# A change to a kernel

A Trainium2 kernel in Tile for eight cores. Each change is traced through the code before it is run; then its result is given, and at the end why.

## The inputs

From the reference program:

~~~python
D_MODEL = 1024
BATCH = 1
SEQ = 512
DEPTH = 2
N_EVEN = (DEPTH + 1) // 2
N_ODD = DEPTH // 2
EPS = 1e-6
N_MOD = 6
ATTN_WIDTH = D_MODEL // 2
HEAD_DIM = 64
N_HEADS = ATTN_WIDTH // HEAD_DIM
Q_PER_KV = 4
N_KV_HEADS = N_HEADS // Q_PER_KV
KV_WIDTH = N_KV_HEADS * HEAD_DIM
WINDOW = 128
BLOCK = 128
CONV_WIDTH = D_MODEL - ATTN_WIDTH
CONV_K = 3
IN_WIDTH = ATTN_WIDTH + 2 * KV_WIDTH + 3 * CONV_WIDTH
SPLITS = (ATTN_WIDTH,
          ATTN_WIDTH + KV_WIDTH,
          ATTN_WIDTH + 2 * KV_WIDTH,
          ATTN_WIDTH + 2 * KV_WIDTH + CONV_WIDTH,
          ATTN_WIDTH + 2 * KV_WIDTH + 2 * CONV_WIDTH)
MIX_OUT_WIDTH = ATTN_WIDTH + CONV_WIDTH
POOL_SIZES = (2, 4, 8, 16)
N_POOL_GROUPS = len(POOL_SIZES)
POOL_GROUP = D_MODEL // N_POOL_GROUPS
N_EXPERTS = 16
N_EXPERT_GROUPS = 4
EXPERTS_PER_GROUP = N_EXPERTS // N_EXPERT_GROUPS
TOP_K = 2
EXPERT_FF = 256
kernel_name = "hybrid_swa_conv_pool_grouped_moe_adaln"
_drawn_inputs = setup_float32
def setup_float32(seed: int = 0) -> dict:
    key = jax.random.key(0)
    ks = jax.random.split(key, 20)
    f32 = jnp.float32
    nrm = lambda k, shape, sc: jax.random.normal(k, shape, f32) * sc
    return {
        "x": nrm(ks[0], (BATCH, SEQ, D_MODEL), 1.0),
        "c": nrm(ks[1], (BATCH, D_MODEL), 1.0),
        "w_ada": nrm(ks[2], (DEPTH, D_MODEL, N_MOD * D_MODEL), 0.5 * D_MODEL ** -0.5),
        "b_ada": nrm(ks[3], (DEPTH, N_MOD * D_MODEL), 0.02),
        "norm_mix": 1.0 + nrm(ks[4], (DEPTH, D_MODEL), 0.05),
        "norm_ffn": 1.0 + nrm(ks[5], (DEPTH, D_MODEL), 0.05),
        "w_in": nrm(ks[6], (N_EVEN, D_MODEL, IN_WIDTH), D_MODEL ** -0.5),
        "w_out": nrm(ks[7], (N_EVEN, MIX_OUT_WIDTH, D_MODEL), MIX_OUT_WIDTH ** -0.5),
        "sinks": nrm(ks[8], (N_EVEN, N_HEADS), 0.5),
        "conv_w": nrm(ks[9], (N_EVEN, CONV_K, CONV_WIDTH), CONV_K ** -0.5),
        "w_pool": nrm(ks[10], (N_ODD, N_POOL_GROUPS, POOL_GROUP, POOL_GROUP), POOL_GROUP ** -0.5),
        "pool_scale": 1.0 + nrm(ks[11], (N_ODD, D_MODEL), 0.1),
        "w_router": nrm(ks[12], (D_MODEL, N_EXPERTS), D_MODEL ** -0.5),
        "b_router": nrm(ks[13], (N_EXPERTS,), 0.01),
        "w_gate": nrm(ks[14], (DEPTH, N_EXPERTS, D_MODEL, EXPERT_FF), D_MODEL ** -0.5),
        "w_up": nrm(ks[15], (DEPTH, N_EXPERTS, D_MODEL, EXPERT_FF), D_MODEL ** -0.5),
        "w_down": nrm(ks[16], (DEPTH, N_EXPERTS, EXPERT_FF, D_MODEL), EXPERT_FF ** -0.5),
        "norm_final": 1.0 + nrm(ks[17], (D_MODEL,), 0.05),
    }
def setup_float32(seed=0):
    import zlib
    import numpy as np
    out = dict(_drawn_inputs(seed))
    spreads = {}
    factors = {'sinks': 3.131}
    for name, (base, spread) in spreads.items():
        noise = np.random.default_rng([zlib.crc32(name.encode()), seed]).standard_normal(out[name].shape)
        drawn = base * np.exp(spread * noise) if base else spread * noise
        out[name] = __import__('jax').numpy.asarray(drawn.astype(out[name].dtype))
    for name, factor in factors.items():
        out[name] = (out[name] * factor).astype(out[name].dtype)
    return out
def setup_inputs():
    return {k: jnp.asarray(v).astype(jnp.bfloat16) for k, v in setup_float32(0).items()}
~~~

## The kernel

This version passes the check below. Parts that the changes do not touch are left out, as marked.

~~~python
from contextlib import ExitStack
import ml_dtypes
import numpy as np
import concourse.bass as bass
from concourse import mybir
BF = mybir.dt.bfloat16
F32 = mybir.dt.float32
I32 = mybir.dt.int32
U32 = mybir.dt.uint32
ALU = mybir.AluOpType
ACTF = mybir.ActivationFunctionType
X = mybir.AxisListType.X
GROUPS = [list(range(8))]
ALL8 = ("core_a", "core_b", "hbm")
EPS = 1e-6
NEG = -1.0e30
CAP = 32
SHARED = {"wada0": "s_wada", "wada1": "s_wada", "x": "s_x", "ysend": "s_x", "uT": "s_ut", "htok": "s_ut", "ht2": "s_ut",
          "hid": "s_hid", "cu": "s_cu", "xh": "s_cu", "h2": "s_cgs", "h3": "s_h3x", "hn": "s_hn", "win": "s_win", "wins": "s_wins", "junk0": "s_wins", "junk1": "s_hid", "gb": "s_gb",
          "h1": "s_h1", "h4": "s_h1", "xoT": "s_h3x", "h1sq": "s_sq", "h2sq": "s_sq", "h3sq": "s_sq",
          "h1b": "s_hb", "h2b": "s_hb", "h3b": "s_hb", "cgs": "s_cgs"}
def _order(tc, a, b, sync):
    cls = mybir.DependencyClass.Sync if sync else mybir.DependencyClass.NoSync
    tc.add_manual_dep(a.ins, b.ins.name, mybir.DependencyInfo(cls, mybir.DependencyReason.DATA), reason="order")
class _InOrder:
    def __init__(self, tc, engine):
        self.tc, self.engine, self.last = tc, engine, None
    def __getattr__(self, name):
        call = getattr(self.engine, name)
        def run(*args, **kw):
            inst = call(*args, **kw)
            if self.last is not None:
                _order(self.tc, inst, self.last, False)
            self.last = inst
            return inst
        return run
def input_shard_spec():
    return {
        "c": (None, ALL8),
        "w_ada": (None, ALL8, None),
        "w_gate": (None, ALL8, None, None),
        "w_up": (None, ALL8, None, None),
        "w_down": (None, ALL8, None, None),
    }
def _tables():
# ... lines 46 to 51 left out
    slot = (np.arange(4)[:, None] * 64 + np.arange(32)[None, :]).astype(np.float64)
    t["iotap"] = np.tile(slot.reshape(-1), (128, 1))
    p2 = np.zeros((2, 4, 2, 16))
    for b in range(2):
        p2[b] = slot[:, None, 16 * b:16 * b + 16]
    t["iotap2"] = np.tile(p2.reshape(-1), (128, 1))
    t["iota4"] = np.tile(np.arange(4), (128, 1))
    t["iota64"] = np.tile(np.arange(4) * 64, (128, 1))
# ... lines 60 to 63 left out
    t["mlt"] = np.tile(mlt.reshape(-1), (128, 1))
# ... lines 65 to 74 left out
def _attn_bias():
    i = np.arange(128)[:, None]
    j = np.arange(256)[None, :]
    dist = i + 128 - j
    ok = (dist >= 0) & (dist < 128)
    out = np.zeros((8, 128, 256), np.float32)
    for h in range(8):
        out[h] = np.where(ok, dist * 2.0 ** (-(h + 1.0)), -NEG)
    return out.reshape(8 * 128, 256)
# ... lines 84 to 99 left out
def kernel(tc, ins, outs):
    nc = tc.nc
    G, SP = nc.gpsimd, nc.sync
    T, V, S = _InOrder(tc, nc.tensor), _InOrder(tc, nc.vector), _InOrder(tc, nc.scalar)
    GO = _InOrder(tc, nc.gpsimd)
    out = outs[0]
    with tc.sbuf_pool(name="sb", bufs=1) as sb, tc.sbuf_pool(name="wk", bufs=2) as wk, \
            tc.psum_pool(name="pb", bufs=5) as pb, tc.psum_pool(name="pm", bufs=3) as pm, ExitStack() as stack:
        uid = [0]
        def st(shape, dt, name):
            uid[0] += 1
            tag = SHARED.get(name, "%s_%d" % (name, uid[0]))
            return sb.tile(shape, dt, name="%s_%d" % (name, uid[0]), tag=tag)
        def big(shape, dt=F32):
            return pb.tile(shape, dt, name="big", tag="big")
        def small(shape, dt=F32):
            return pm.tile(shape, dt, name="small", tag="small")
        def after(a, b, sync=True):
            _order(tc, a, b, sync)
        queue = []
        def load(depth=3, gate=None, **kw):
            d = SP.dma_start(**kw)
            if queue:
                after(d, queue[-1], sync=False)
            if depth and len(queue) >= depth:
                after(d, queue[-depth])
            if gate is not None:
                after(d, gate)
            if depth:
                queue.append(d)
            return d
        ada_in = [st([128, 8, n], F32, "adaall") for n in (16, 32, 48)]
# ... lines 132 to 139 left out
        free_sems = list(cc.sems)
        def send(dst, src, **pattern):
            sem = free_sems.pop(0)
            inc = cc.remote_dma_broadcast_einops(dst, src, remote_sem=sem, **pattern)
            cc.wait_inc(sem, inc, acquire=[dst])
# ... lines 145 to 149 left out
        S.dma_start(out=c_sb[:], in_=ins["c"][0, :].rearrange("(p o) -> p o", o=1))
        S.dma_start(out=ident_t[:], in_=ctab_d[:, 0:128])
        x_sb = st([128, 4, 1024], BF, "x")
        wada0 = st([128, 6144], BF, "wada0")
        def ldx(i):
            load(20, out=x_sb[:, i, :], in_=ins["x"][0, i * 128:(i + 1) * 128, :])
        def ldada0(i, **kw):
            load(out=wada0[:, i * 1024:(i + 1) * 1024], in_=ins["w_ada"][0, :, i * 1024:(i + 1) * 1024], **kw)
# ... lines 158 to 163 left out
        onesc = onesc_t[:]
        cu = st([128, 514], BF, "cu")
        V.memset(cu[:], 0.0)
        convw = st([128, 3], BF, "convw")
        V.memset(convw[:], 0.0)
        gs8s, gpays = [], []
        for l in range(2):
            g8 = st([64, 8], F32, "gs8")
            V.memset(g8[:], NEG)
            gs8s.append(g8)
            gp_ = st([16, 8, CAP], BF, "gpay")
            V.memset(gp_[:], 0.0)
            gpays.append(gp_)
        ldx(0)
        ldx(1)
        ldada0(0, depth=20)
        ldada0(1, depth=20)
        pid = SP.partition_id()
        kvh = SP.snap(pid // 4)
        ldx(2)
        ldx(3)
        rowsA = st([96, 128], BF, "rowsA")
        G.dma_start(out=rowsA[:], in_=ins["b_ada"][:, :].rearrange("l (r p) -> (l r) p", p=128))
        rowsB = st([48, 128], BF, "rowsB")
        for k, nm in enumerate(("norm_mix", "norm_ffn")):
            G.dma_start(out=rowsB[k * 16:(k + 1) * 16, :], in_=ins[nm][:, :].rearrange("l (r p) -> (l r) p", p=128))
        G.dma_start(out=rowsB[32:40, :], in_=ins["norm_final"][:].rearrange("(r p) -> r p", p=128))
        G.dma_start(out=rowsB[40:48, :], in_=ins["pool_scale"][0, :].rearrange("(r p) -> r p", p=128))
        win = st([128, 8, 3, 128], BF, "win")
        w_in = ins["w_in"][0]
        def ldwin(m, lo, o):
            load(20, out=win[:, :, m, lo:lo + 64], in_=w_in[:, bass.ds(o, 64)].rearrange("(k p) c -> p k c", p=128))
        ldwin(0, 0, pid * 64)
        ldwin(1, 0, kvh * 64 + 512)
        ldwin(0, 64, pid * 64 + 768)
        ldwin(1, 64, pid * 64 + 1280)
        ldwin(2, 0, kvh * 64 + 640)
        ldwin(2, 64, pid * 64 + 1792)
        bias_d = nc.inline_tensor(_attn_bias(), name="abias")
        abias = st([128, 256], F32, "abias")
        load(0, out=abias[:], in_=bias_d[bass.ds(pid * 128, 128), :])
        sink = st([128, 1], BF, "sink")
        load(0, out=sink[:], in_=ins["sinks"][0:1, bass.ds(pid, 1)].partition_broadcast(128).rearrange("p a b -> p (a b)"))
        load(0, out=convw[64:128, :], in_=ins["conv_w"][0][:, bass.ds(pid * 64, 64)].rearrange("k c -> c k"),
             allow_slow_non_contiguous=True)
        for i in range(2, 6):
            ldada0(i)
        load(0, out=cb[:], in_=ctab_d[:, 128:])
        xo = st([64, 1024], BF, "xo")
        load(0, out=xo[:], in_=ins["x"][0][bass.ds(pid * 64, 64), :])
        wr_b = st([128, 8, 16], BF, "wr_b")
        load(0, out=wr_b[:], in_=ins["w_router"][:, :].rearrange("(k p) e -> p k e", p=128))
        br_b = st([64, 16], BF, "br_b")
        load(0, out=br_b[:], in_=ins["b_router"][:].partition_broadcast(64))
        wout = st([128, 8, 1024], BF, "wout")
        for r in range(0, 8, 2):
            for k in range(2):
                load(4, out=wout[k * 64:(k + 1) * 64, r:r + 2, :],
                     in_=ins["w_out"][0, k * 512 + r * 64:k * 512 + (r + 2) * 64, :].rearrange("(r p) c -> p r c", p=64))
        wg = st([128, 2, 2, 8, 256], BF, "wg")
        wu = st([128, 2, 2, 8, 256], BF, "wu")
        wd = st([128, 2, 2, 2, 1024], BF, "wd")
        def ldup(l, gate=None):
            for k in range(0, 8, 4):
                for e in range(2):
                    load(out=wg[:, l, e, k:k + 4], gate=gate,
                         in_=ins["w_gate"][l, e, k * 128:(k + 4) * 128, :].rearrange("(k p) f -> p k f", p=128))
                    gate = None
                    load(out=wu[:, l, e, k:k + 4], in_=ins["w_up"][l, e, k * 128:(k + 4) * 128, :].rearrange("(k p) f -> p k f", p=128))
        def lddown(l, gate=None):
            for e in range(2):
                for f in range(2):
                    load(out=wd[:, l, e, f], gate=gate, in_=ins["w_down"][l, e, f * 128:(f + 1) * 128, :])
                    gate = None
        def cbs(k, p=128):
            return cb[0:p, off[k][0] - 128:off[k][1] - 128]
        ident = ident_t[:]
        dummy = st([128, 1], F32, "dummy")
        S.activation(out=dummy[:], in_=zer[:, 0:1], func=ACTF.Tanh)
        def warm(n, w=512):
            ps = small([128, 512])
            for _ in range(n):
                T.matmul(ps[:, 0:w], lhsT=zer[:, 0:128], rhs=zer[:, 0:w], start=True, stop=True)
        def rsqrt(dst, mean, on_pool=False):
            p = dst.shape[0]
            t = wk.tile([p, 1], F32, name="rs_t")
            (GO if on_pool else V).tensor_scalar(out=t[:], in0=mean, scalar1=EPS, scalar2=None, op0=ALU.add)
            GO.tensor_tensor(out=dst, in0=t[:], in1=mhalf[0:p, :], op=ALU.pow)
        cth = st([128, 1], F32, "cth")
        S.activation(out=cth[:], in_=c_sb[:], func=ACTF.Tanh, scale=0.5)
        cnd = st([128, 1], F32, "cnd")
        V.tensor_scalar(out=cnd[:], in0=cth[:], scalar1=0.5, scalar2=0.5, op0=ALU.mult, op1=ALU.add)
        cnd2 = st([128, 1], F32, "cnd2")
        V.tensor_tensor(out=cnd2[:], in0=cnd[:], in1=c_sb[:], op=ALU.mult)
        chl = st([128, 2], BF, "chl")
        V.tensor_copy(chl[:, 0:1], cnd2[:])
        V.tensor_tensor(out=chl[:, 1:2], in0=cnd2[:], in1=chl[:, 0:1], op=ALU.subtract)
# ... lines 261 to 263 left out
        gam = st([128, 48], F32, "gam")
        def ada_part(k, l, w, c0, c1):
            n = c1 - c0
            ps = small([128, n, 2])
            for i in range(n):
                T.matmul(ps[:, i, :], lhsT=w[:, (c0 + i) * 128:(c0 + i + 1) * 128], rhs=chl[:], start=True, stop=True)
            part = st([128, n], F32, "adap")
            V.tensor_reduce(out=part[:], in_=ps[:], axis=X, op=ALU.add)
            return part
        def ada_join(k, l, c0, c1):
            msl = mod[:, l * 48 + c0:l * 48 + c1]
            V.tensor_reduce(out=msl, in_=ada_in[k][:].rearrange("p r n -> p n r"), axis=X, op=ALU.add)
            V.tensor_tensor(out=msl, in0=msl, in1=badaT[:, l * 48 + c0:l * 48 + c1], op=ALU.add)
        def md(l, j):
            return mod[:, l * 48 + j * 8:l * 48 + j * 8 + 8]
        def scale_of(l, j, gcol, name):
            t = st([128, 8], F32, name)
            V.scalar_tensor_tensor(out=t[:], in0=md(l, j), scalar=1.0, in1=gam[:, gcol:gcol + 8], op0=ALU.add, op1=ALU.mult)
            return t
# ... lines 283 to 286 left out
        def moments(i):
            q = wk.tile([128, 2], F32, name="half_ss")
            if i < 3:
                if i % 2 == 0:
                    junk = st([128, 1024], BF, "junk0")
                    S.activation(out=junk[:], in_=x_sb[:, i, :], func=ACTF.Square, scale=1.0 / 32, accum_out=ss0[:, i:i + 1])
                else:
                    junk = st([128, 1024], BF, "junk1")
                    V.tensor_tensor_reduce(out=junk[:], in0=x_sb[:, i, :], in1=x_sb[:, i, :], scale=1.0 / 1024, scalar=0.0,
                                           op0=ALU.mult, op1=ALU.add, accum_out=ss0[:, i:i + 1])
            else:
                junk = st([128, 1024], BF, "junk0")
                S.activation(out=junk[:, 0:512], in_=x_sb[:, i, 0:512], func=ACTF.Square, scale=1.0 / 32, accum_out=q[:, 0:1])
                junk = st([128, 1024], BF, "junk1")
                V.tensor_tensor_reduce(out=junk[:, 512:], in0=x_sb[:, i, 512:], in1=x_sb[:, i, 512:], scale=1.0 / 1024, scalar=0.0,
                                       op0=ALU.mult, op1=ALU.add, accum_out=q[:, 1:2])
                GO.tensor_tensor(out=ss0[:, i:i + 1], in0=q[:, 0:1], in1=q[:, 1:2], op=ALU.add)
            rsqrt(rstd0[:, i:i + 1], ss0[:, i:i + 1], on_pool=True)
        def xtile(i):
            V.tensor_scalar(out=diag[:, i, :], in0=ident, scalar1=rstd0[:, i:i + 1], scalar2=None, op0=ALU.mult)
            pss = []
            for hf in range(2):
                ps = big([128, 4, 128])
                for k in range(4):
                    dt = hf * 4 + k
                    T.matmul(ps[:, k, :], lhsT=x_sb[:, i, dt * 128:(dt + 1) * 128], rhs=diag[:, i, :], start=True, stop=True)
                pss.append(ps)
            return pss
        def xput(i, pss):
            for hf in range(2):
                o = uT[:, hf * 4:hf * 4 + 4, i * 128:(i + 1) * 128]
                (V.tensor_copy(o, pss[hf][:]) if hf else S.copy(out=o, in_=pss[hf][:]))
        moments(0)
        moments(1)
        p0 = xtile(0)
        p1 = xtile(1)
        moments(2)
        xput(0, p0)
        part0 = ada_part(0, 0, wada0, 0, 16)
        send(ada_in[0][:], part0[:], repeat="R p f -> S p R f")
        xput(1, p1)
        tpa = small([128, 96], BF)
        T.transpose(tpa[:], rowsA[:], ident[0:96, 0:96])
        tpb = small([128, 48], BF)
        T.transpose(tpb[:], rowsB[:], ident[0:48, 0:48])
        moments(3)
        p2 = xtile(2)
        xput(2, p2)
        V.tensor_copy(badaT[:], tpa[:])
        V.tensor_copy(gam[:], tpb[:])
        p3 = xtile(3)
        warm(5)
        ada_join(0, 0, 0, 16)
        a1_0 = scale_of(0, 1, 0, "a1_0")
        b1b = st([128, 8], BF, "b1b")
        V.tensor_copy(b1b[:], md(0, 0))
        xput(3, p3)
        wins = st([128, 8, 3, 128], BF, "wins")
        for dt in range(8):
            if dt % 2 == 0:
                V.tensor_scalar(out=wins[:, dt], in0=win[:, dt], scalar1=a1_0[:, dt:dt + 1], scalar2=None, op0=ALU.mult)
            else:
                S.activation(out=wins[:, dt], in_=win[:, dt], func=ACTF.Copy, scale=a1_0[:, dt:dt + 1])
        pbp = small([128, 3])
        for m in range(3):
            for dt in range(8):
                T.matmul(pbp[:, m:m + 1], lhsT=win[:, dt, m, :], rhs=b1b[:, dt:dt + 1], start=(dt == 0), stop=(dt == 7))
        pbs = st([128, 3], F32, "pbs")
        V.tensor_copy(pbs[:], pbp[:])
        nqb = st([128, 1], F32, "nqb")
        V.tensor_scalar(out=nqb[:], in0=pbp[:, 0:1], scalar1=-0.125, scalar2=None, op0=ALU.mult)
# ... lines 358 to 366 left out
        wr_f = st([128, 8, 16], F32, "wr_f")
# ... lines 368 to 385 left out
        rden = st([128, 4], F32, "rden")
        def project(hh, m):
            c0, c1 = hh * 256, hh * 256 + 256
            ps = big([128, 256])
            for dt in range(8):
                T.matmul(ps[:], lhsT=wins[:, dt, m, :], rhs=uT[:, dt, c0:c1], start=(dt == 0), stop=(dt == 7))
            if m == 0:
                S.activation(out=qT[:, c0:c1], in_=ps[0:64, :], func=ACTF.Identity, scale=-0.125, bias=nqb[0:64, :])
                S.activation(out=bgs[64:128, c0:c1], in_=ps[64:128, :], func=ACTF.Identity, bias=pbs[64:128, 0:1])
            elif m == 1:
                V.tensor_scalar(out=kT[:, c0:c1], in0=ps[0:64, :], scalar1=pbs[0:64, 1:2], scalar2=None, op0=ALU.add)
                S.activation(out=cgs[64:128, c0:c1], in_=ps[64:128, :], func=ACTF.Identity, bias=pbs[64:128, 1:2])
            else:
                S.activation(out=vT[:, c0:c1], in_=ps[0:64, :], func=ACTF.Identity, bias=pbs[0:64, 2:3])
                V.scalar_tensor_tensor(out=cu[64:128, 2 + c0:2 + c1], in0=ps[64:128, :], scalar=pbs[64:128, 2:3],
                                       in1=cgs[64:128, c0:c1], op0=ALU.add, op1=ALU.mult)
        def conv_out(hh):
            c0, c1 = hh * 256, hh * 256 + 256
            ps = big([128, 256])
            for k in range(3):
                T.matmul(ps[:], lhsT=diagc[:, k, :], rhs=cu[:, c0 + k:c1 + k], start=(k == 0), stop=(k == 2))
            V.tensor_tensor(out=catT[64:128, c0:c1], in0=ps[64:128, :], in1=bgs[64:128, c0:c1], op=ALU.mult)
        prob = {}
        def scores(b):
            k0 = 0 if b else 128
            ps = big([128, 256])
            T.matmul(ps[:, k0:], lhsT=qT[:, b * 128:(b + 1) * 128], rhs=kT[:, (b - 1) * 128 + k0:(b + 1) * 128],
                     start=True, stop=True)
            s = wk.tile([128, 256], F32, name="score")
            V.tensor_tensor_reduce(out=s[:, k0:], in0=ps[:, k0:], in1=abias[:, k0:], scale=1.0, scalar=nsink[:, 0:1],
                                   op0=ALU.add, op1=ALU.min, accum_out=nmx[:, b:b + 1])
            p = st([128, 256], BF, "prob")
            S.activation(out=p[:, k0:], in_=s[:, k0:], func=ACTF.Exp, scale=-1.0, bias=nmx[:, b:b + 1],
                         accum_out=sm[:, b:b + 1])
            prob[b] = p
        def values(hh):
            sl = slice(2 * hh, 2 * hh + 2)
            psv = small([128, 2, 64], BF)
            for i, b in enumerate((2 * hh, 2 * hh + 1)):
                T.transpose(psv[:, i, :], vT[:, b * 128:(b + 1) * 128], ident[0:64, 0:64])
            S.copy(out=vtok[:, sl, :], in_=psv[:])
        def normalise(hh):
            sl = slice(2 * hh, 2 * hh + 2)
            S.activation(out=es[:, sl], in_=nmx[:, sl], func=ACTF.Exp, bias=sink_f[:, 0:1])
            V.tensor_tensor(out=den[:, sl], in0=sm[:, sl], in1=es[:, sl], op=ALU.add)
            V.reciprocal(out=rden[:, sl], in_=den[:, sl])
            for b in (2 * hh, 2 * hh + 1):
                k0 = 0 if b else 128
                pn = st([128, 256], BF, "pn")
                V.tensor_scalar(out=pn[:, k0:], in0=prob[b][:, k0:], scalar1=rden[:, b:b + 1], scalar2=None, op0=ALU.mult)
                prob[b] = pn
        def weigh(hh):
            for b in (2 * hh, 2 * hh + 1):
                k0 = 0 if b else 128
                pn = prob[b]
                pt = small([128, 256], BF)
                if b:
                    T.transpose(pt[:, 0:128], pn[:, 0:128], ident)
                T.transpose(pt[:, 128:256], pn[:, 128:256], ident)
                pT = wk.tile([128, 256], BF, name="pT")
                (V.tensor_copy(pT[:, k0:], pt[:, k0:]) if b % 2 else S.copy(out=pT[:, k0:], in_=pt[:, k0:]))
                prob[b] = pT
            for b in (2 * hh, 2 * hh + 1):
                pT = prob[b]
                ov = small([64, 128])
                if b:
                    T.matmul(ov[:], lhsT=vtok[:, b - 1, :], rhs=pT[:, 0:128], start=True, stop=False)
                T.matmul(ov[:], lhsT=vtok[:, b, :], rhs=pT[:, 128:256], start=(b == 0), stop=True)
                (S.copy(out=catT[0:64, b * 128:(b + 1) * 128], in_=ov[:]) if b % 2 else
                 V.tensor_copy(catT[0:64, b * 128:(b + 1) * 128], ov[:]))
        project(0, 0)
        project(0, 1)
        project(0, 2)
        scores(0)
        scores(1)
        project(1, 0)
        values(0)
        project(1, 1)
        normalise(0)
        project(1, 2)
        scores(2)
        scores(3)
        part1 = ada_part(1, 0, wada0, 16, 48)
        send(ada_in[1][:], part1[:], repeat="R p f -> S p R f")
        weigh(0)
        values(1)
        conv_out(0)
        normalise(1)
        conv_out(1)
        weigh(1)
        send(cat[:], catT[:].rearrange("p (s t) -> p s t", s=8), rearrange="R p S f -> S p R f")
        ada_join(1, 0, 16, 48)
        def moe_consts(l):
            a2 = scale_of(l, 4, 16 + 8 * l, "a2")
            w = st([128, 8, 16], F32, "wrp")
            GO.tensor_tensor(out=w[:], in0=wr_f[:], in1=a2[:].unsqueeze(2).to_broadcast([128, 8, 16]), op=ALU.mult)
            mc[l] = [a2, w, None]
        def moe_bias(l):
            ps = small([64, 16])
            for dt in range(8):
                T.matmul(ps[:], lhsT=md(l, 3)[:, dt:dt + 1].to_broadcast([128, 64]), rhs=wr_f[:, dt, :], start=(dt == 0), stop=(dt == 7))
            k = st([64, 16], F32, "cst")
            V.tensor_copy(k[:], ps[:])
            mc[l][2] = k
        mc = {}
        moe_consts(0)
        xoT = st([128, 8, 64], F32, "xoT")
        for hf in range(2):
            ps = small([128, 4, 64], BF)
            for k in range(4):
                dt = hf * 4 + k
                T.transpose(ps[:, k, :], xo[:, dt * 128:(dt + 1) * 128], ident[0:64, 0:64])
            S.copy(out=xoT[:, hf * 4:hf * 4 + 4, :], in_=ps[:])
        moe_bias(0)
        def residual(ps2, base, gcol, name, cast=True):
            h = st([128, 8, 64], F32, name)
            sq = st([128, 8, 64] if cast else [128, 8, 2, 64], BF, name + "sq")
            hb = st([128, 8, 64], BF, name + "b") if cast else None
            for hf in range(2):
                hv = h[:, hf * 4:hf * 4 + 4, :]
                t = wk.tile([128, 4, 64], F32, name="res_t")
                V.tensor_tensor(out=t[:], in0=ps2[hf][:], in1=gcol[:, hf * 4:hf * 4 + 4].unsqueeze(2).to_broadcast([128, 4, 64]), op=ALU.mult)
                V.tensor_tensor(out=hv, in0=t[:], in1=base[:, hf * 4:hf * 4 + 4, :], op=ALU.add)
                hs = h[:, hf * 4:hf * 4 + 4, :]
                S.activation(out=sq[:, hf * 4:hf * 4 + 4], in_=hs if cast else hs.unsqueeze(2).to_broadcast([128, 4, 2, 64]),
                             func=ACTF.Square, scale=1.0 / 32)
            if cast:
                for hf in range(2):
                    S.copy(out=hb[:, hf * 4:hf * 4 + 4, :], in_=h[:, hf * 4:hf * 4 + 4, :])
            return h, sq, hb
        def token_rstd(sq, name):
            ps = small([64, 1])
            for dt in range(8):
                T.matmul(ps[:], lhsT=sq[:, dt, :], rhs=onesc, start=(dt == 0), stop=(dt == 7))
            r = st([64, 1], F32, name + "r")
            rsqrt(r[:], ps[:])
            return r
        def to_tokens(hb):
            ps = small([64, 8, 128], BF)
            for dt in range(8):
                T.transpose(ps[:, dt, :], hb[:, dt, :], ident)
            return ps
        def moe(l, h, sq, hb, side, mid, tail, n_warm):
            a2, wrp, cst = mc[l]
            raw = small([64, 16])
            msq = small([64, 1])
            for hf in range(2):
                for dt in range(hf * 4, hf * 4 + 4):
                    T.matmul(raw[:], lhsT=h[:, dt, :], rhs=wrp[:, dt, :], start=(dt == 0), stop=(dt == 7))
                for dt in range(hf * 4, hf * 4 + 4):
                    T.matmul(msq[:], lhsT=sq[:, dt, :], rhs=onesc, start=(dt == 0), stop=(dt == 7))
            rstd = st([64, 1], F32, "rstd")
            rsqrt(rstd[:], msq[:])
            lg = st([64, 16], F32, "lg")
            V.scalar_tensor_tensor(out=lg[:], in0=raw[:], scalar=rstd[:, 0:1], in1=cst[:], op0=ALU.mult, op1=ALU.add)
            th = st([64, 16], F32, "th")
            th_i = S.activation(out=th[:], in_=lg[:], func=ACTF.Tanh, scale=0.5)
            htok = st([64, 1024], BF, "htok")
            pst = to_tokens(hb)
            after(S.copy(out=htok[:], in_=pst[:].rearrange("p a b -> p (a b)")), th_i, sync=False)
            bi = st([64, 16], F32, "bi")
            V.scalar_tensor_tensor(out=bi[:], in0=th[:], scalar=0.5, in1=br_h[:], op0=ALU.mult, op1=ALU.add)
            b3 = bi[:].rearrange("p (g j) -> p g j", g=4)
            bi_i = b3.unsqueeze(2).to_broadcast([64, 4, 4, 4])
            bi_j = b3.unsqueeze(3).to_broadcast([64, 4, 4, 4])
            pair = st([64, 4, 16], F32, "pair")
            V.tensor_tensor(out=pair[:].rearrange("p g (j i) -> p g j i", j=4), in0=bi_i, in1=bi_j, op=ALU.add)
            gs8 = gs8s[l]
            offd = pair[:, :, 1:16].rearrange("p g (a b) -> p g a b", a=3)[:, :, :, 0:4]
            V.tensor_reduce(out=gs8[:, 0:4], in_=offd, axis=mybir.AxisListType.XY, op=ALU.max)
            mx8 = st([64, 8], F32, "mx8")
# ... lines 557 to 559 left out
            oh = st([64, 4], BF, "oh")
            V.tensor_tensor(out=oh[:], in0=cbs("iota4", 64), in1=ix8[:, 0:1].to_broadcast([64, 4]), op=ALU.is_equal)
            cum = small([64, 4])
            T.matmul(cum[:], lhsT=cbs("ones", 1), rhs=cbs("iota64", 1), start=True, stop=False)
            T.matmul(cum[:], lhsT=cbs("upper", 64), rhs=oh[:], start=False, stop=True)
            slot = st([64, 1], F32, "slot")
            sj = st([64, 4], F32, "sj")
            V.tensor_tensor_reduce(out=sj[:], in0=cum[:], in1=oh[:], scale=1.0, scalar=0.0, op0=ALU.mult, op1=ALU.add,
                                   accum_out=slot[:])
            Pr = st([64, 128], BF, "Pr")
            V.tensor_scalar(out=Pr[:], in0=cbs("iotap", 64), scalar1=slot[:, 0:1], scalar2=rstd[:, 0:1],
                            op0=ALU.is_equal, op1=ALU.mult)
            xss = []
            for hf in range(2):
                xs = big([128, 4, 128])
                for k in range(4):
                    dt = hf * 4 + k
                    T.matmul(xs[:, k, :], lhsT=htok[:, dt * 128:(dt + 1) * 128], rhs=Pr[:], start=True, stop=True)
                xss.append(xs)
            side()
            for hf in range(2):
                xs = xss[hf]
                py = wk.tile([128, 8, 4, CAP], BF, name="pay")
                for k in range(4):
                    dt = hf * 4 + k
                    o = py[:, :, k, :].rearrange("p (g h) s -> p g h s", g=4)
                    i_ = xs[:, k, :].rearrange("p (g s) -> p g s", g=4).unsqueeze(2).to_broadcast([128, 4, 2, 32])
                    if k % 2 == 0:
                        last = V.tensor_scalar(out=o, in0=i_, scalar1=a2[:, dt:dt + 1], scalar2=md(l, 3)[:, dt:dt + 1],
                                        op0=ALU.mult, op1=ALU.add)
                    else:
                        S.activation(out=o, in_=i_, func=ACTF.Identity, scale=a2[:, dt:dt + 1],
                                     bias=md(l, 3)[:, dt:dt + 1])
                send(rcv[l][hf][:].rearrange("p r n s -> p r (n s)"), py[:].rearrange("p r n s -> p r (n s)"),
                     rearrange="R p S f -> S p R f")
            gt = st([64, 4, 4, 4], F32, "gt")
            ge = st([64, 4, 4, 4], F32, "ge")
            V.tensor_tensor(out=gt[:], in0=bi_i, in1=bi_j, op=ALU.is_gt)
            V.tensor_tensor(out=ge[:], in0=bi_i, in1=bi_j, op=ALU.is_ge)
            P = st([64, 128], BF, "P")
# ... lines 600 to 604 left out
            rank = st([64, 16], F32, "rank")
            V.tensor_reduce(out=rank[:].rearrange("p (g j) -> p g j", g=4), in_=gt[:], axis=X, op=ALU.add)
            scs = st([64, 16], F32, "scs")
            GO.tensor_scalar(out=scs[:], in0=th[:], scalar1=0.5, scalar2=0.5, op0=ALU.mult, op1=ALU.add)
            gsel = st([64, 16], F32, "gsel")
            V.scalar_tensor_tensor(out=gsel[:], in0=rank[:], scalar=2.0, in1=scs[:], op0=ALU.is_lt, op1=ALU.mult)
            gsg = st([64, 4, 4], F32, "gsg")
            V.tensor_tensor(out=gsg[:], in0=gsel[:].rearrange("p (g j) -> p g j", g=4),
                            in1=oh[:].unsqueeze(2).to_broadcast([64, 4, 4]), op=ALU.mult)
            g4 = st([64, 4], F32, "g4")
            V.tensor_reduce(out=g4[:], in_=gsg[:].rearrange("p g j -> p j g"), axis=X, op=ALU.add)
# ... lines 616 to 623 left out
            def up(hf, ef):
                e, f = ef // 2, ef % 2
                for q, w in enumerate((wg, wu)):
                    for k in range(4):
                        dt = hf * 4 + k
                        mm = T.matmul(hps[ef][:, q, :], lhsT=w[:, l, e, dt, f * 128:(f + 1) * 128], rhs=rcv[l][hf][:, :, k, :],
                                      start=(dt == 0 and q == 0), stop=(dt == 7 and q == 1))
                return mm
# ... lines 632 to 641 left out
            PT = st([128, 2, 64], BF, "PT")
# ... lines 643 to 654 left out
            for ef in range(4):
# ... lines 656 to 658 left out
                tg = wk.tile([128, 256], F32, name="tg")
                S.activation(out=tg[:], in_=ps[:, 0, :], func=ACTF.Tanh, scale=0.5)
                bb = wk.tile([128, 256], BF, name="bb")
                V.tensor_tensor(out=bb[:], in0=ps[:, 1, :], in1=gb[:, ef // 2, :], op=ALU.mult)
                aa = wk.tile([128, 256], BF, name="aa")
# ... lines 664 to 691 left out
        for hf in range(2):
            ps = big([128, 4, 64])
            for k in range(4):
                dt = hf * 4 + k
                for r in range(8):
                    mm = T.matmul(ps[:, k, :], lhsT=wout[:, r, dt * 128:(dt + 1) * 128], rhs=cat[:, r, :],
                                  start=(r == 0), stop=(r == 7))
                    first = first or mm
            mixps.append(ps)
        ldup(0, first)
        wada1 = st([128, 6144], BF, "wada1")
        for i in range(6):
            load(out=wada1[:, i * 1024:(i + 1) * 1024], in_=ins["w_ada"][1, :, i * 1024:(i + 1) * 1024])
        wpool = st([128, 8, 256], BF, "wpool")
        pool_d = nc.inline_tensor(_pool_tables(), name="ptab")
        ptab = st([128, 2, 4, 64], BF, "ptab")
        def later_loads(gate):
            lddown(0, gate)
            for i in range(2):
                load(out=wpool[:, i * 4:i * 4 + 4], in_=ins["w_pool"][0, i * 2:i * 2 + 2].rearrange("g (c p) e -> p (g c) e", p=128))
            load(0, out=ptab[:].rearrange("p a g t -> p (a g t)"), in_=pool_d[bass.ds(pid * 128, 128), :])
            ldup(1)
            lddown(1)
        def layer1_ada():
            part = ada_part(2, 1, wada1, 0, 48)
            send(ada_in[2][:], part[:], repeat="R p f -> S p R f")
        h1, sq1, hb1 = residual(mixps, xoT, md(0, 2), "h1")
        h2, sq2, hb2 = residual(moe(0, h1, sq1, hb1, lambda: None, later_loads, layer1_ada, 26), h1, md(0, 5), "h2")
        ada_join(2, 1, 0, 48)
        moe_consts(1)
        a1_1 = scale_of(1, 1, 8, "a1_1")
        psg = st([128, 8], F32, "psg")
        V.tensor_tensor(out=psg[:], in0=gam[:, 40:48], in1=md(1, 2), op=ALU.mult)
        rs1 = token_rstd(sq2, "p1")
        pst2 = to_tokens(hb2)
        xh = st([64, 1024], BF, "xh")
        pv = pst2[:].rearrange("p a b -> p (a b)")
        V.tensor_scalar(out=xh[32:64, 0:512], in0=pv[32:64, 0:512], scalar1=rs1[32:64, 0:1], scalar2=None, op0=ALU.mult)
        S.activation(out=xh[32:64, 512:1024], in_=pv[32:64, 512:1024], func=ACTF.Copy, scale=rs1[32:64, 0:1])
        ht2 = st([64, 1024], BF, "ht2")
        S.copy(out=ht2[:, 0:512], in_=pv[:, 0:512])
        V.tensor_copy(ht2[:, 512:1024], pv[:, 512:1024])
        send(xhalo[:], xh[48:64, :], repeat="R p f -> S (R p) f")
        Mr = st([64, 256], BF, "Mr")
        V.tensor_scalar(out=Mr[:], in0=ptab[0:64, 0].rearrange("p g t -> p (g t)"), scalar1=rs1[:, 0:1], scalar2=None, op0=ALU.mult)
        pooled = st([128, 8, 64], BF, "pooled")
        pps = [big([128, 4, 64]) for _ in range(2)]
        for dt in range(8):
            g = dt // 2
            T.matmul(pps[dt // 4][:, dt % 4, :], lhsT=ht2[:, dt * 128:(dt + 1) * 128], rhs=Mr[:, g * 64:(g + 1) * 64],
                     start=(dt % 4 == 0), stop=False)
        warm(12, 128)
        for dt in range(8):
            g = dt // 2
            T.matmul(pps[dt // 4][:, dt % 4, :], lhsT=xhalo[:, dt * 128:(dt + 1) * 128], rhs=ptab[:, 1, g, :], start=False,
                     stop=(dt % 4 == 3))
        for hf in range(2):
            V.tensor_tensor(out=pooled[:, hf * 4:hf * 4 + 4, :], in0=pps[hf][:],
                            in1=a1_1[:, hf * 4:hf * 4 + 4].unsqueeze(2).to_broadcast([128, 4, 64]), op=ALU.mult)
        plps = []
        for hf in range(2):
            ps = big([128, 4, 64])
            for k in range(4):
                dt = hf * 4 + k
                g = dt // 2
                for cc_ in range(2):
                    T.matmul(ps[:, k, :], lhsT=wpool[:, 2 * g + cc_, (dt % 2) * 128:(dt % 2 + 1) * 128], rhs=pooled[:, 2 * g + cc_, :],
                             start=(cc_ == 0), stop=(cc_ == 1))
            plps.append(ps)
        moe_bias(1)
        h3, sq3, hb3 = residual(plps, h2, psg, "h3")
        h4, sq4, hb4 = residual(moe(1, h3, sq3, hb3, lambda: None, lambda start: None, lambda: None, 28), h3, md(1, 5), "h4", cast=False)
        rps = small([128, 1])
        for dt in range(8):
            T.matmul(rps[:], lhsT=sq4[:, dt].rearrange("p c t -> p (c t)"), rhs=onesc, start=(dt == 0), stop=(dt == 7))
        rsf = st([128, 1], F32, "rsf")
        rsqrt(rsf[:], rps[:])
        hn = st([128, 4, 2, 64], F32, "hn")
        V.tensor_tensor(out=hn[:].rearrange("p k c t -> p c k t"), in0=h4[:].rearrange("p (c k) t -> p c k t", c=2),
                        in1=gam[:, 32:40].rearrange("p (c k) -> p c k", c=2).unsqueeze(3).to_broadcast([128, 2, 4, 64]), op=ALU.mult)
        for q in range(2):
            ps = big([128, 2, 128])
            for k in range(2):
                T.transpose(ps[:, k, :], hn[:, q * 2 + k].rearrange("p c t -> p (c t)"), identf[:])
            o = st([128, 256], BF, "otk")
            i_ = ps[:].rearrange("p a b -> p (a b)")
            if q == 0:
                V.tensor_scalar(out=o[:], in0=i_, scalar1=rsf[:, 0:1], scalar2=None, op0=ALU.mult)
            else:
                S.activation(out=o[:], in_=i_, func=ACTF.Copy, scale=rsf[:, 0:1])
            send(oall[q][:], o[:], repeat="R p f -> S p R f")
        for q in range(2):
            for c in range(2):
# ... lines 785 to 788 left out
~~~

## The check

Each version is built for the chip and then run in the instruction-level simulator with its race detector on. The run must end, and the outputs must be finite and agree with the reference within bounds. A version can fail by a data race, a semaphore race, a deadlock, NaN or inf, wrong values, a read of memory that it has not written, or a refusal by the build. The simulator fills memory that was never written with NaN and refuses most reads of bytes that still belong to an earlier tile. Tile gives a tile its slot at its first write; tiles of one tag take their slots in the order in which the code first writes them, while other ready work may be reordered; a deadlock over slots is found when the kernel is built.

## Change 1, to the kernel above

~~~diff
--- before.py
+++ after.py
@@ -180,8 +180,6 @@
         ldada0(1, depth=20)
         pid = SP.partition_id()
         kvh = SP.snap(pid // 4)
-        ldx(2)
-        ldx(3)
         rowsA = st([96, 128], BF, "rowsA")
         G.dma_start(out=rowsA[:], in_=ins["b_ada"][:, :].rearrange("l (r p) -> (l r) p", p=128))
         rowsB = st([48, 128], BF, "rowsB")
@@ -199,6 +197,8 @@
         ldwin(1, 64, pid * 64 + 1280)
         ldwin(2, 0, kvh * 64 + 640)
         ldwin(2, 64, pid * 64 + 1792)
+        ldx(2)
+        ldx(3)
         bias_d = nc.inline_tensor(_attn_bias(), name="abias")
         abias = st([128, 256], F32, "abias")
         load(0, out=abias[:], in_=bias_d[bass.ds(pid * 128, 128), :])
@@ -320,7 +320,6 @@
         moments(1)
         p0 = xtile(0)
         p1 = xtile(1)
-        moments(2)
         xput(0, p0)
         part0 = ada_part(0, 0, wada0, 0, 16)
         send(ada_in[0][:], part0[:], repeat="R p f -> S p R f")
@@ -329,18 +328,13 @@
         T.transpose(tpa[:], rowsA[:], ident[0:96, 0:96])
         tpb = small([128, 48], BF)
         T.transpose(tpb[:], rowsB[:], ident[0:48, 0:48])
-        moments(3)
-        p2 = xtile(2)
-        xput(2, p2)
         V.tensor_copy(badaT[:], tpa[:])
         V.tensor_copy(gam[:], tpb[:])
-        p3 = xtile(3)
         warm(5)
         ada_join(0, 0, 0, 16)
         a1_0 = scale_of(0, 1, 0, "a1_0")
         b1b = st([128, 8], BF, "b1b")
         V.tensor_copy(b1b[:], md(0, 0))
-        xput(3, p3)
         wins = st([128, 8, 3, 128], BF, "wins")
         for dt in range(8):
             if dt % 2 == 0:
@@ -434,7 +428,7 @@
                 pn = st([128, 256], BF, "pn")
                 V.tensor_scalar(out=pn[:, k0:], in0=prob[b][:, k0:], scalar1=rden[:, b:b + 1], scalar2=None, op0=ALU.mult)
                 prob[b] = pn
-        def weigh(hh):
+        def weigh_in(hh):
             for b in (2 * hh, 2 * hh + 1):
                 k0 = 0 if b else 128
                 pn = prob[b]
@@ -445,6 +439,7 @@
                 pT = wk.tile([128, 256], BF, name="pT")
                 (V.tensor_copy(pT[:, k0:], pt[:, k0:]) if b % 2 else S.copy(out=pT[:, k0:], in_=pt[:, k0:]))
                 prob[b] = pT
+        def weigh_out(hh):
             for b in (2 * hh, 2 * hh + 1):
                 pT = prob[b]
                 ov = small([64, 128])
@@ -458,32 +453,45 @@
         project(0, 2)
         scores(0)
         scores(1)
+        moments(2)
+        moments(3)
+        normalise(0)
+        p2 = xtile(2)
+        values(0)
+        xput(2, p2)
+        p3 = xtile(3)
+        xput(3, p3)
+        part1 = ada_part(1, 0, wada0, 16, 48)
+        send(ada_in[1][:], part1[:], repeat="R p f -> S p R f")
+        weigh_in(0)
         project(1, 0)
-        values(0)
         project(1, 1)
-        normalise(0)
+        weigh_out(0)
+        conv_out(0)
         project(1, 2)
         scores(2)
         scores(3)
-        part1 = ada_part(1, 0, wada0, 16, 48)
-        send(ada_in[1][:], part1[:], repeat="R p f -> S p R f")
-        weigh(0)
+        ada_join(1, 0, 16, 48)
         values(1)
-        conv_out(0)
         normalise(1)
         conv_out(1)
-        weigh(1)
+        weigh_in(1)
+        weigh_out(1)
         send(cat[:], catT[:].rearrange("p (s t) -> p s t", s=8), rearrange="R p S f -> S p R f")
-        ada_join(1, 0, 16, 48)
         def moe_consts(l):
             a2 = scale_of(l, 4, 16 + 8 * l, "a2")
             w = st([128, 8, 16], F32, "wrp")
             GO.tensor_tensor(out=w[:], in0=wr_f[:], in1=a2[:].unsqueeze(2).to_broadcast([128, 8, 16]), op=ALU.mult)
             mc[l] = [a2, w, None]
         def moe_bias(l):
+            b2 = st([128, 8, 2], BF, "b2hl")
+            V.tensor_copy(b2[:, :, 0], md(l, 3))
+            V.tensor_tensor(out=b2[:, :, 1], in0=md(l, 3), in1=b2[:, :, 0], op=ALU.subtract)
             ps = small([64, 16])
             for dt in range(8):
-                T.matmul(ps[:], lhsT=md(l, 3)[:, dt:dt + 1].to_broadcast([128, 64]), rhs=wr_f[:, dt, :], start=(dt == 0), stop=(dt == 7))
+                for j in range(2):
+                    T.matmul(ps[:], lhsT=b2[:, dt, j:j + 1].to_broadcast([128, 64]), rhs=wr_b[:, dt, :],
+                             start=(dt == 0 and j == 0), stop=(dt == 7 and j == 1))
             k = st([64, 16], F32, "cst")
             V.tensor_copy(k[:], ps[:])
             mc[l][2] = k
@@ -497,6 +505,7 @@
                 T.transpose(ps[:, k, :], xo[:, dt * 128:(dt + 1) * 128], ident[0:64, 0:64])
             S.copy(out=xoT[:, hf * 4:hf * 4 + 4, :], in_=ps[:])
         moe_bias(0)
+        warm(3)
         def residual(ps2, base, gcol, name, cast=True):
             h = st([128, 8, 64], F32, name)
             sq = st([128, 8, 64] if cast else [128, 8, 2, 64], BF, name + "sq")
@@ -521,11 +530,14 @@
             rsqrt(r[:], ps[:])
             return r
         def to_tokens(hb):
-            ps = small([64, 8, 128], BF)
-            for dt in range(8):
-                T.transpose(ps[:, dt, :], hb[:, dt, :], ident)
-            return ps
-        def moe(l, h, sq, hb, side, mid, tail, n_warm):
+            pair = []
+            for hf in range(2):
+                ps = small([64, 4, 128], BF)
+                for k in range(4):
+                    T.transpose(ps[:, k, :], hb[:, hf * 4 + k, :], ident)
+                pair.append(ps)
+            return pair
+        def moe(l, h, sq, hb, mid, tail, n_warm):
             a2, wrp, cst = mc[l]
             raw = small([64, 16])
             msq = small([64, 1])
@@ -542,7 +554,9 @@
             th_i = S.activation(out=th[:], in_=lg[:], func=ACTF.Tanh, scale=0.5)
             htok = st([64, 1024], BF, "htok")
             pst = to_tokens(hb)
-            after(S.copy(out=htok[:], in_=pst[:].rearrange("p a b -> p (a b)")), th_i, sync=False)
+            S.copy(out=htok[:, 0:512], in_=pst[0][:].rearrange("p a b -> p (a b)"))
+            S.copy(out=htok[:, 512:1024], in_=pst[1][:].rearrange("p a b -> p (a b)"))
+            warm(14, 128)
             bi = st([64, 16], F32, "bi")
             V.scalar_tensor_tensor(out=bi[:], in0=th[:], scalar=0.5, in1=br_h[:], op0=ALU.mult, op1=ALU.add)
             b3 = bi[:].rearrange("p (g j) -> p g j", g=4)
@@ -569,27 +583,31 @@
             Pr = st([64, 128], BF, "Pr")
             V.tensor_scalar(out=Pr[:], in0=cbs("iotap", 64), scalar1=slot[:, 0:1], scalar2=rstd[:, 0:1],
                             op0=ALU.is_equal, op1=ALU.mult)
+            warm(5, 128)
+            mine = []
             xss = []
-            for hf in range(2):
-                xs = big([128, 4, 128])
-                for k in range(4):
-                    dt = hf * 4 + k
+            for q in range(4):
+                xs = big([128, 2, 128])
+                for k in range(2):
+                    dt = q * 2 + k
                     T.matmul(xs[:, k, :], lhsT=htok[:, dt * 128:(dt + 1) * 128], rhs=Pr[:], start=True, stop=True)
                 xss.append(xs)
-            side()
             for hf in range(2):
-                xs = xss[hf]
                 py = wk.tile([128, 8, 4, CAP], BF, name="pay")
-                for k in range(4):
+                for k in (0, 2, 1, 3):
                     dt = hf * 4 + k
                     o = py[:, :, k, :].rearrange("p (g h) s -> p g h s", g=4)
-                    i_ = xs[:, k, :].rearrange("p (g s) -> p g s", g=4).unsqueeze(2).to_broadcast([128, 4, 2, 32])
-                    if k % 2 == 0:
+                    i_ = xss[dt // 2][:, k % 2, :].rearrange("p (g s) -> p g s", g=4).unsqueeze(2).to_broadcast([128, 4, 2, 32])
+                    if k < 2:
                         last = V.tensor_scalar(out=o, in0=i_, scalar1=a2[:, dt:dt + 1], scalar2=md(l, 3)[:, dt:dt + 1],
-                                        op0=ALU.mult, op1=ALU.add)
+                                               op0=ALU.mult, op1=ALU.add)
+                        mine.append(last)
                     else:
-                        S.activation(out=o, in_=i_, func=ACTF.Identity, scale=a2[:, dt:dt + 1],
-                                     bias=md(l, 3)[:, dt:dt + 1])
+                        act = S.activation(out=o, in_=i_, func=ACTF.Identity, scale=a2[:, dt:dt + 1],
+                                           bias=md(l, 3)[:, dt:dt + 1])
+                        for v in mine[-2:]:
+                            tc.declare_no_dep(act.ins, v.ins, reason="other columns of the payload")
+                            tc.declare_no_dep(v.ins, act.ins, reason="other columns of the payload")
                 send(rcv[l][hf][:].rearrange("p r n s -> p r (n s)"), py[:].rearrange("p r n s -> p r (n s)"),
                      rearrange="R p S f -> S p R f")
             gt = st([64, 4, 4, 4], F32, "gt")
@@ -716,7 +734,7 @@
             part = ada_part(2, 1, wada1, 0, 48)
             send(ada_in[2][:], part[:], repeat="R p f -> S p R f")
         h1, sq1, hb1 = residual(mixps, xoT, md(0, 2), "h1")
-        h2, sq2, hb2 = residual(moe(0, h1, sq1, hb1, lambda: None, later_loads, layer1_ada, 26), h1, md(0, 5), "h2")
+        h2, sq2, hb2 = residual(moe(0, h1, sq1, hb1, later_loads, layer1_ada, 30), h1, md(0, 5), "h2")
         ada_join(2, 1, 0, 48)
         moe_consts(1)
         a1_1 = scale_of(1, 1, 8, "a1_1")
@@ -725,12 +743,13 @@
         rs1 = token_rstd(sq2, "p1")
         pst2 = to_tokens(hb2)
         xh = st([64, 1024], BF, "xh")
-        pv = pst2[:].rearrange("p a b -> p (a b)")
-        V.tensor_scalar(out=xh[32:64, 0:512], in0=pv[32:64, 0:512], scalar1=rs1[32:64, 0:1], scalar2=None, op0=ALU.mult)
-        S.activation(out=xh[32:64, 512:1024], in_=pv[32:64, 512:1024], func=ACTF.Copy, scale=rs1[32:64, 0:1])
+        pv = [p[:].rearrange("p a b -> p (a b)") for p in pst2]
         ht2 = st([64, 1024], BF, "ht2")
-        S.copy(out=ht2[:, 0:512], in_=pv[:, 0:512])
-        V.tensor_copy(ht2[:, 512:1024], pv[:, 512:1024])
+        V.tensor_scalar(out=xh[32:64, 0:512], in0=pv[0][32:64], scalar1=rs1[32:64, 0:1], scalar2=None, op0=ALU.mult)
+        S.activation(out=xh[32:64, 512:1024], in_=pv[1][32:64], func=ACTF.Copy, scale=rs1[32:64, 0:1])
+        V.tensor_copy(ht2[:, 0:512], pv[0])
+        S.copy(out=ht2[:, 512:1024], in_=pv[1])
+        warm(14, 128)
         send(xhalo[:], xh[48:64, :], repeat="R p f -> S (R p) f")
         Mr = st([64, 256], BF, "Mr")
         V.tensor_scalar(out=Mr[:], in0=ptab[0:64, 0].rearrange("p g t -> p (g t)"), scalar1=rs1[:, 0:1], scalar2=None, op0=ALU.mult)
@@ -740,7 +759,7 @@
             g = dt // 2
             T.matmul(pps[dt // 4][:, dt % 4, :], lhsT=ht2[:, dt * 128:(dt + 1) * 128], rhs=Mr[:, g * 64:(g + 1) * 64],
                      start=(dt % 4 == 0), stop=False)
-        warm(12, 128)
+        moe_bias(1)
         for dt in range(8):
             g = dt // 2
             T.matmul(pps[dt // 4][:, dt % 4, :], lhsT=xhalo[:, dt * 128:(dt + 1) * 128], rhs=ptab[:, 1, g, :], start=False,
@@ -758,21 +777,27 @@
                     T.matmul(ps[:, k, :], lhsT=wpool[:, 2 * g + cc_, (dt % 2) * 128:(dt % 2 + 1) * 128], rhs=pooled[:, 2 * g + cc_, :],
                              start=(cc_ == 0), stop=(cc_ == 1))
             plps.append(ps)
-        moe_bias(1)
         h3, sq3, hb3 = residual(plps, h2, psg, "h3")
-        h4, sq4, hb4 = residual(moe(1, h3, sq3, hb3, lambda: None, lambda start: None, lambda: None, 28), h3, md(1, 5), "h4", cast=False)
+        h4, sq4, hb4 = residual(moe(1, h3, sq3, hb3, lambda start: None, lambda: None, 30), h3, md(1, 5), "h4", cast=False)
+        hn = st([128, 4, 2, 64], F32, "hn")
+        for q in range(2):
+            V.tensor_tensor(out=hn[:, q * 2:q * 2 + 2].rearrange("p k c t -> p c k t"),
+                            in0=h4[:].rearrange("p (c k) t -> p c k t", c=2)[:, :, q * 2:q * 2 + 2],
+                            in1=gam[:, 32:40].rearrange("p (c k) -> p c k", c=2)[:, :, q * 2:q * 2 + 2].unsqueeze(3).to_broadcast([128, 2, 2, 64]),
+                            op=ALU.mult)
         rps = small([128, 1])
         for dt in range(8):
             T.matmul(rps[:], lhsT=sq4[:, dt].rearrange("p c t -> p (c t)"), rhs=onesc, start=(dt == 0), stop=(dt == 7))
         rsf = st([128, 1], F32, "rsf")
         rsqrt(rsf[:], rps[:])
-        hn = st([128, 4, 2, 64], F32, "hn")
-        V.tensor_tensor(out=hn[:].rearrange("p k c t -> p c k t"), in0=h4[:].rearrange("p (c k) t -> p c k t", c=2),
-                        in1=gam[:, 32:40].rearrange("p (c k) -> p c k", c=2).unsqueeze(3).to_broadcast([128, 2, 4, 64]), op=ALU.mult)
+        tps = []
         for q in range(2):
             ps = big([128, 2, 128])
             for k in range(2):
                 T.transpose(ps[:, k, :], hn[:, q * 2 + k].rearrange("p c t -> p (c t)"), identf[:])
+            tps.append(ps)
+        for q in range(2):
+            ps = tps[q]
             o = st([128, 256], BF, "otk")
             i_ = ps[:].rearrange("p a b -> p (a b)")
             if q == 0:
~~~

### Trace

1. The diff, in its order:
- `ldx(2)`, `ldx(3)`: moved behind the six `ldwin` loads; they touch `x_sb` and the load queue.
- `moments(2)`, `moments(3)`, `xtile`/`xput` 2 and 3: taken out of the opening and put after `scores(1)`. They touch `x_sb`, `ss0`, `rstd0`, `diag`, `uT`, big banks, and tags `s_wins` (`junk0`) and `s_hid` (`junk1`).
- `weigh`: split into `weigh_in` and `weigh_out`; small banks, `pT`, `catT`.
- Attention order: `normalise(0)`, `part1`, `conv_out(0)` and `ada_join(1, ...)` move up, `project(1, *)` moves down.
- `moe_bias`: a bf16 high/low pair `b2` against `wr_b` instead of fp32 against `wr_f`; `warm(3)` follows.
- `to_tokens`: two small tiles instead of one; `moe` loses `side` and gains two `warm` calls.
- Payload: four big tiles `xss`, two `declare_no_dep` per ACT write.
- Calls of `moe`, `pv` as a list, `moe_bias(1)` earlier, `hn` in two halves, final transposes gathered in `tps`.

2. Load queue. Before `ldx(2)` it holds x0, x1, two `ldada0`, six `ldwin`: 10 entries. `ldx` passes depth 20, and `len(queue) >= depth` is false at 10 and 11, so only the order edges apply. `x_sb[:, 2]` and `[:, 3]` are written before `moments(2)` and `moments(3)` read them. Closed by `load(20, out=x_sb[:, i, :], ...)` preceding both.

3. Tags of the moved `moments`. For i = 2, `i < 3` and `i % 2 == 0` hold, so the lines are `junk = st([128, 1024], BF, "junk0")` and `S.activation(out=junk[:], in_=x_sb[:, i, :], func=ACTF.Square, ...)`. Each `st` call makes a new tile with `tag = SHARED.get(name, ...)`. `SHARED` has `"wins": "s_wins"` and `"junk0": "s_wins"`, and the pool is `tc.sbuf_pool(name="sb", bufs=1)`. The tag therefore has one slot.
   First writes in `s_wins`, old order: junk0 (i=0), junk0 (i=2), junk0 (i=3), then wins. All three junk tiles were finished before `wins` needed the slot.
   New order: junk0 (i=0), wins (`V.tensor_scalar(out=wins[:, dt], ...)`, dt = 0), junk0 (i=2), junk0 (i=3).
   Question: is `wins` finished with when junk0 of i=2 is first written?

4. Readers of `wins`. `project` reads `lhsT=wins[:, dt, m, :]` for every call. `project(0, 0)`, `(0, 1)` and `(0, 2)` stand ahead of `moments(2)`. `project(1, 0)`, `(1, 1)` and `(1, 2)` stand behind `xput(3, p3)`. A tile's release depends on all of its accessors, so `wins` keeps the slot until the last matmul of `project(1, 2)`, dt = 7, has read it. The Square of `moments(2)` must wait for that matmul.

5. Can `project(1, 0)` run first? Its moving operand is `uT[:, dt, c0:c1]` with c0 = 256, c1 = 512. Columns 256..383 are written by `xput(2, p2)`: `o = uT[:, hf * 4:hf * 4 + 4, i * 128:(i + 1) * 128]`. That copies the PSUM of `xtile(2)`, whose matmuls use `diag[:, 2, :]`, built by `scalar1=rstd0[:, i:i + 1]`. `rstd0[:, 2:3]` comes from `rsqrt(rstd0[:, i:i + 1], ss0[:, i:i + 1], on_pool=True)`, and `ss0[:, 2:3]` is the `accum_out` of that same Square.
   The circle: Square(2) waits for the slot; the slot waits for `project(1, *)`; `project(1, 0)` waits for `uT` columns 256..383; those wait for Square(2).
   Every link is a data dependence or the slot, so reordering of ready work cannot break it. `_InOrder` adds more edges in the same direction: on T `xtile(2)` precedes `project(1, 0)`, and on S the Square precedes its evacuations.

6. Could junk0 land elsewhere? `wins` is [128, 8, 3, 128] BF, 6144 bytes per partition, and junk0 is 2048 bytes. Same tag means the same slot, sized to the largest, and no second slot exists with `bufs=1`. `SHARED` is not in the diff; the first hunk starts at line 180 on both sides, so nothing above it shifted. The circle stands.
   `junk1` of i = 3 uses `s_hid`, earlier held by junk1 of i = 1, which is finished; `hid` comes later. That one closes.

7. Attention order otherwise. `conv_out(0)` reads `cu` columns 0..257 for k = 0..2; the memset gives 0..1, and partitions 0..63 of the rest, and `project(0, 2)` gives 2..257 on partitions 64..127. `weigh_out(0)` uses `vtok` 0 and 1 from `values(0)`. `part1` reads `wada0` columns 2048..6143, from `ldada0(2)` to `(5)`. These close.

8. `moe_bias`: operands are both bf16, `wr_b` is loaded whole by `load(0, out=wr_b[:], ...)`, and one group of 16 matmuls has one start and one stop. `md(0, 3)` is columns 24..31, written by `ada_join(1, 0, 16, 48)` beforehand. It closes.

9. `to_tokens` in `moe`: small has three slots. `raw`, `msq` and the first half fill them; the second half waits for `raw`, which V's `lg` frees, and `lg` needs no later T work. The halves are copied by S after `th`. No circle here.

10. Payload: for hf = 0, V takes k = 0, 1 from `xss[0]` and S takes k = 2, 3 from `xss[1]`. Two live tiles never share a bank, so the collision between two engines that the Trainium skill's PSUM page describes does not arise. In `py` the k slices are separate bytes, so the `declare_no_dep` pairs cover disjoint writes. Four big tiles fit in five slots if the left-out holders allow; those lines are left out.

11. `moe` arguments: `(l, h, sq, hb, mid, tail, n_warm)` gets seven in both calls. `hn` halves write k = 0, 1 and 2, 3, all before the transposes. `pv[0]`, `pv[1]` are both [64, 512]. These close.

12. Weighing: the one fault is the `s_wins` circle of steps 3 to 6. It holds on every schedule and is met while the slots are assigned, before any run. No read of a stale tile can occur first, since the junk tile never obtains the slot. The forecast is a deadlock found by the build: `moments(2)` needs the bytes of `wins`, which `project(1, *)` still has to read, and `project(1, 0)` needs the result of `moments(2)`.

Verdict before the run: it deadlocks (chance of passing: 3 in 100).

### Result

The version deadlocked.

~~~text
concourse.bass_interp.DeadlockException: Deadlock detected!
Tile junk0_86_417 (needed by I-418, InstActivation from kernel.py::31) is waiting for a slot of tag 's_wins' of pool 'sb' (bufs=1); all of that tag's slots are held by wins_61_303.
If the tiles on a line above must be live at the same time, raise bufs= for their tag or give some of them another tag.
Core 0, ins I-420, InstTensorScalarPtr from kernel.py::31 deadlocked waiting for instruction I-418, InstActivation from kernel.py::31 to complete in instruction I-420
Core 0, ins I-421, InstTensorTensor from kernel.py::31 deadlocked waiting for instruction I-420, InstTensorScalarPtr from kernel.py::31 to complete in instruction I-421
Core 0, ins I-432, InstTensorTensor from kernel.py::31 deadloc
~~~

## Trying a fix

Steps 3 to 6 found it: `junk0_86_417` is the Square output of `moments(2)`, and `wins_61_303` holds the one slot of `s_wins`. The `junk0` of i = 3 has the same fault. Both need a slot free of `wins`; `s_hid`, already large enough, adds no bytes.

~~~diff
--- before.py
+++ after.py
@@ -289,5 +289,5 @@
             if i < 3:
                 if i % 2 == 0:
-                    junk = st([128, 1024], BF, "junk0")
+                    junk = st([128, 1024], BF, "junk1" if i else "junk0")
                     S.activation(out=junk[:], in_=x_sb[:, i, :], func=ACTF.Square, scale=1.0 / 32, accum_out=ss0[:, i:i + 1])
                 else:
@@ -296,5 +296,5 @@
                                            op0=ALU.mult, op1=ALU.add, accum_out=ss0[:, i:i + 1])
             else:
-                junk = st([128, 1024], BF, "junk0")
+                junk = st([128, 1024], BF, "junk1")
                 S.activation(out=junk[:, 0:512], in_=x_sb[:, i, 0:512], func=ACTF.Square, scale=1.0 / 32, accum_out=q[:, 0:1])
                 junk = st([128, 1024], BF, "junk1")
~~~

The late Squares take `s_hid` in turn: i = 1, i = 2, then the two halves of i = 3, each released by its own instruction before `hid` is written. `wins` then waits only for the Square of i = 0, so no circle remains and no byte is added. The halves of i = 3 now run one after the other. What remains is a fault the build had hidden, most likely around `declare_no_dep` or the big slots of the left-out lines. Chance of passing: 77 in 100.

The patched version passed the check.

The run confirms that the circle is gone and that no second fault showed; the patched version was not run on a chip. The patch cures the fault but adds order: the halves of i = 3 no longer overlap. "The late Squares take `s_hid` in turn: i = 1" is wrong, since i = 1 is early and V's `tensor_tensor_reduce`; the second half of i = 3 is also a `tensor_tensor_reduce` on V. That `hid` is written after all of them rests on lines left out of the listing.

## Why change 1 failed

With `bufs=1`, a tag has one slot, and its holder keeps it until the last access; no access of the holder may therefore depend on an instruction that writes the tile that waits. The code's pool line and the message give the rule. Before the change, all three `junk0` tiles were first written ahead of `wins`, and no reader of theirs waited for it, which protected the sharing.

On a chip. The build stops while the instructions are being ordered, so no program exists and nothing reaches a chip.

The trace in hindsight. The forecast was right. Steps 3 to 5 decided it: the new first-write order in `s_wins`, the late readers of `wins`, and the path from Square(2) back to `project(1, 0)`. The message confirms the holder, the waiter and the tag.

Recounted, these numbers hold: 10 queue entries before `ldx(2)`, 6144 and 2048 bytes, `uT` columns 256 to 383 from `xput(2, p2)`, `conv_out(0)` reading `cu` columns 0 to 257, and 16 matmuls in `moe_bias`. Step 1 miscounts the `declare_no_dep` calls: the loop over `mine[-2:]` makes two for the first ACT write of each `moe` call and four for each of the other three. Step 9 has the second half wait for `raw`, but `msq` can be freed earlier, since `rsqrt` reads it before `lg` reads `raw`. Neither slip touches the forecast.

Step 10's slot count rests on left-out lines, as it says. The patched version keeps the moved loads, projections and payload code, so the conclusions of steps 2 and 7 to 11 are borne out in the simulator as a whole, though no run tested one of them alone.

To carry over. When work is moved later past the first write of another tile under the same tag in a `bufs=1` pool, list the tag's first writes in the new order and check that no access of the holder depends on an instruction that writes the waiting tile. This holds even where that tile is scratch that nothing reads, since the same instruction may have another output, as `accum_out` is here.
